# A change to a kernel

A Trainium2 kernel in raw Bass for eight cores. Each change is traced through the code before it is run; then its result is given, and at the end why.

## The inputs

From the reference program:

~~~python
D_MODEL = 1024
BATCH = 8
SEQ = 4096
DEPTH = 1
DA_HEADS = 4
DA_V_DIM = D_MODEL // (2 * DA_HEADS)
DA_HEAD_DIM = DA_V_DIM // 2
A_QK = DA_HEADS * 2 * DA_HEAD_DIM
A_V = DA_HEADS * DA_V_DIM
Q_BLOCK = 128
GLA_HEADS = 4
GLA_DV = D_MODEL // (2 * GLA_HEADS)
GLA_DK = GLA_DV // 2
B_QK = GLA_HEADS * GLA_DK
B_V = GLA_HEADS * GLA_DV
GLA_GATE_RANK = 16
GLA_TAU = 16.0
GLA_CHUNK = 64
RMS_EPS = 1e-6
SPLITS = (A_QK, A_QK, A_V, A_V,
          B_QK, B_QK, B_V, B_V, GLA_GATE_RANK,
          D_MODEL, D_MODEL)
D_IN = sum(SPLITS)
kernel_name = 'hybrid_diffattn_gla_gated_merge'
def setup_inputs(seed: int = 0) -> dict:
    key = jax.random.key(seed)
    ks = jax.random.split(key, 16)
    L = DEPTH
    nrm = jax.random.normal
    f32 = jnp.float32
    return {
        'x': nrm(ks[0], (BATCH, SEQ, D_MODEL), f32),
        'g_pre': 1.0 + 0.05 * nrm(ks[1], (L, D_MODEL), f32),
        'w_in': nrm(ks[2], (L, D_MODEL, D_IN), f32) * D_MODEL ** -0.5,
        'lam_q1': 0.1 * nrm(ks[3], (L, DA_HEAD_DIM), f32),
        'lam_k1': 0.1 * nrm(ks[4], (L, DA_HEAD_DIM), f32),
        'lam_q2': 0.1 * nrm(ks[5], (L, DA_HEAD_DIM), f32),
        'lam_k2': 0.1 * nrm(ks[6], (L, DA_HEAD_DIM), f32),
        'g_sub_a': 1.0 + 0.05 * nrm(ks[7], (L, DA_V_DIM), f32),
        'w_alpha': nrm(ks[8], (L, GLA_GATE_RANK, B_QK), f32) * GLA_GATE_RANK ** -0.5,
        'b_alpha': 0.1 * nrm(ks[9], (L, B_QK), f32),
        'g_sub_b': 1.0 + 0.05 * nrm(ks[10], (L, GLA_DV), f32),
        'w_up_a': nrm(ks[11], (L, A_V, D_MODEL), f32) * A_V ** -0.5,
        'w_up_b': nrm(ks[12], (L, B_V, D_MODEL), f32) * B_V ** -0.5,
        'w_out': nrm(ks[13], (L, D_MODEL, D_MODEL), f32) * D_MODEL ** -0.5,
        'g_post': 1.0 + 0.05 * nrm(ks[14], (L, D_MODEL), f32),
    }
~~~

## The kernel

This version passes the check below. Parts that the changes do not touch are left out, as marked.

~~~python
import math
from contextlib import ExitStack
import numpy as np
import ml_dtypes
import concourse.bass as bass
import concourse.mybir as mybir
from concourse.bass_utils import run_bass_kernel_spmd
F32 = mybir.dt.float32
BF16 = mybir.dt.bfloat16
AF = mybir.ActivationFunctionType
ALU = mybir.AluOpType
AX = mybir.AxisListType
S = 4096
# ... lines 14 to 23 left out
NSLOT = 7
# ... lines 25 to 83 left out
def schedule():
# ... lines 85 to 271 left out
    def core_units(t, k, gap, scrap):
        none = (gap, lambda: None)
        core = [step(0.0, "g_decay", t, 0), bstep(0.6 * k, "g_khat", t), none]
        for s in range(4):
            core += [bstep(0.3 * k, "g_at", t, s)]
            core += [step(0.0, "g_ew1", t, s - 1, scrap)] if s >= 1 else [none]
            core += [bstep(0.6 * k, "g_o", t, s)]
# ... lines 279 to 327 left out
    def u_f(t):
# ... lines 329 to 334 left out
        for s in range(4):
            for hh in range(2):
                u = chain(8, lambda lo, hi, *b, s=s, hh=hh: put("wo", t, s, hh, st["i"], lo, hi, *b),
                          lambda *b, s=s, hh=hh: put("wo_out", t, s, hh, *b))
                if s == 0 and hh == 0:
                    u = before(u, lambda: st.update(i=[acquire(f"WO{i}") for i in range(4)]))
                if hh == 0:
# ... lines 342 to 344 left out
                if hh == (0 if t == LAST else 1) and s > 0:
# ... lines 346 to 491 left out
            while units and done[0] + 0.5 * units[0][0] <= target:
                c, f = units.pop(0)
                f()
                done[0] += c
                if c > 0:
                    run_post()
        i = 0
        for h in range(4):
            for kb in range(0, 4 * t + 4, 2):
                if prev:
                    pv(*prev[0])
                    run_post()
                pump(total * (i + 0.8) / nsteps)
                if prev:
                    pv(*prev[1])
                scores(t, h, kb)
                run_post()
                i += 2
                pump(total * i / nsteps)
                prev = [(t, h, kb), (t, h, kb + 1)]
        run_units(units)
        if t == 0:
            put("constants", 2)
            x_limit(len(XROWS))
    pv(*prev[0])
    pv(*prev[1])
    body = last_e[1]
    for _, f in body[0:4] + [bstep(0.4, "g_tr", LAST, 3)] + body[4:] + u_f(LAST):
        f()
        run_post()
    return plan
DMA_SEMS = ([f"stg{i}" for i in range(NSTG)] + [f"w_store{i}" for i in range(NSLOT)] + [f"w_load{i}" for i in range(NSLOT)]
            + [f"const{i}" for i in range(3)] + [f"x{i}" for i in range(8)] + [f"out{i}" for i in range(3)])
# ... lines 525 to 531 stand in the diff
    def inc(self, ins, sem, *events, by=1):
        ins.then_inc(self.sems[sem], by)
        self.count[sem] = self.count.get(sem, 0) + by
        for e in events:
            assert e not in self.value, e
            self.value[e] = (sem, self.count[sem])
    def at(self, event):
        return self.known[event] if self.known else ("act_out", 1)
class Queue:
    def __init__(self, engine, counts):
        self.engine = engine
        self.counts = counts
        self.held = {}
    def wait_ge(self, *event):
        sem, value = self.counts.at(event)
        if self.held.get(sem, 0) < value:
            self.engine.wait_ge(self.counts.sems[sem], value)
            self.held[sem] = value
    def on(self, ins, *event):
        sem, value = self.counts.at(event)
        if self.held.get(sem, 0) < value:
            ins._wait_ge(self.counts.sems[sem], value)
            self.held[sem] = value
        return ins
def _build(known=None):
    nc = bass.Bass("TRN2", target_bir_lowering=False)
    def din(name, shape, dt=F32):
        return nc.dram_tensor(name, shape, dt, kind="ExternalInput").ap()
    x = din("x", [S, D])
    w_in = din("w_in", [D, DIN])
    w_up_a = din("w_up_a", [512, D])
    w_up_b = din("w_up_b", [512, D])
    w_out = din("w_out", [D, D])
# ... lines 565 to 575 left out
    C = Counts(known)
    inc = C.inc
    plan = schedule()
    with ExitStack() as es:
        def SB(name, shape, dt):
            return es.enter_context(nc.sbuf_tensor("sb_" + name, shape, dt))
        def PSM(name, shape, dt):
            return es.enter_context(nc.psum_tensor("ps_" + name, shape, dt))
        KT = SB("KT", [128, 4, S], BF16)
        V = SB("V", [128, 4 * NT, 4, 130], BF16)
# ... lines 586 to 605 left out
        PT = [SB(f"PT{i}", [128, 2, 512], BF16) for i in range(2)]
# ... lines 607 to 611 left out
        state = SB("state", [128, 2, 128], F32)
        stbf = SB("stbf", [128, 2, 128], BF16)
# ... lines 614 to 633 left out
        ssz = SB("ssz", [128, 64], F32)
        rsz = SB("rsz", [128, 32], F32)
# ... lines 636 to 644 left out
        BANK = {n: PSM(n, [128, 512], F32) for n in ("q0", "q1", "q2", "f0", "f1", "oa0", "oa1", "oa2")}
        poa = [BANK[f"oa{i}"] for i in range(3)]
        tmpo_h = tmpo[:].rearrange("p (a m) c -> p a m c", m=2)
        V_rows = V[:].rearrange("p a b c -> p (a b c)")
        XBUF = ([xb[i][:] for i in range(3)] + [scr[:, 2 * i:2 * i + 2, :].rearrange("p a b -> p (a b)") for i in range(3)]
                + [tmpo[:].rearrange("p a b -> p (a b)"), V_rows[:, 28 * 520:28 * 520 + 2048].bitcast(F32)])
        STG = ([KT[:, i // 2, 2048 + (i % 2) * 1024:2048 + (i % 2 + 1) * 1024].bitcast(F32) for i in range(8)]
               + [V_rows[:, 16 * 520 + i * 1024:16 * 520 + (i + 1) * 1024].bitcast(F32) for i in range(8)])
        def gate_buf(nm, t, jj, own):
            src = hT[(t + 1) % 2][:].rearrange("p a b -> p (a b)").bitcast(F32).rearrange("p (a b) -> p a b", a=4) if own else scr
            return src[:, (0 if nm == "a" else 2) + jj % 2, :]
        def z_buf(s):
            zp = 2 * ((s + 2) % 3)
            return scr[:, zp:zp + 2, :]
        for nm in ENGINE_SEMS + DMA_SEMS:
            C.sems[nm] = es.enter_context(nc.semaphore(nm))
        block = es.enter_context(nc.Block())
        def bview(b):
            return BANK[b][:, :].bitcast(BF16).rearrange("p (k c) -> p k c", c=128)
        def conv_by(n):
            return "act" if n % 2 == 1 else "dve"
        def conv_io(i, part, half, n_stage):
            kind = PIECES[LOADS[i][0]][0]
            base = wring[:, i % NSLOT, :]
            src = STG[n_stage % NSTG]
            if kind == "fm":
                kc = 2 * part + half
                return base[:, kc * 256:(kc + 1) * 256], src[:, half * 256:(half + 1) * 256], smalls[:, kc:kc + 1]
            dst = base[:, part * 512:(part + 1) * 512]
            if kind == "tm":
                kc = 4 * PIECES[LOADS[i][0]][2] + part
                return dst, src, smalls[:, kc:kc + 1]
            if kind == "up":
                return dst, src, lams[:, 6 + part // 2:7 + part // 2]
            return dst, src, None
        def tensor_program(engine):
            pe = Queue(engine, C)
# ... lines 682 to 687 stand in the diff
                    return
                for c in convs_of(i)[part]:
                    pe.wait_ge("conv", c)
            def fm(key, t, jj, i, lo, hi, b, n):
                if lo == 0:
                    bank_free(b, n)
                    for s in range(4):
                        pe.wait_ge("hT", 4 * t + s)
                for k in range(lo, hi):
                    weights(i, k // 2)
                    c = k * 256 + jj * 128
                    mm = engine.matmul(out=BANK[b][:, :], lhsT=wring[:, i % NSLOT, c:c + 128], rhs=hT[t % 2][:, k, :], start=k == 0,
                                       stop=k == 7)
                if hi == 8:
                    inc(mm, "pe_group", ("full", b, n), ("mm",) + key)
            def tm(key, t, s, i0, i1, lo, hi, b, n):
                if lo == 0:
                    bank_free(b, n)
                    pe.wait_ge("hT", 4 * t + s)
                for k in range(lo, hi):
                    i, kk = (i0, i1)[k // 4], k % 4
                    weights(i, kk)
                    mm = engine.matmul(out=BANK[b][:, :], lhsT=hT[t % 2][:, k, s * 128:(s + 1) * 128],
                                       rhs=wring[:, i % NSLOT, kk * 512:(kk + 1) * 512], start=k == 0, stop=k == 7)
                if hi == 8:
                    inc(mm, "pe_group", ("full", b, n), ("mm",) + key)
            def up(nm, t, jj, i, b, n):
                bank_free(b, n)
                j = jj % 2
                if nm == "b":
                    pe.wait_ge("gbT", t, 3)
                for k in range(4):
                    if nm == "a":
# ... lines 721 to 724 left out
                    mm = engine.matmul(out=BANK[b][:, :], lhsT=wring[:, i % NSLOT, c:c + 128], rhs=src[:, k, :], start=k == 0, stop=k == 3)
                inc(mm, "pe_group", ("full", b, n), ("mm", "u" + nm, t, jj))
            def wo(t, s, hh, i4, lo, hi, b, n):
                if lo == 0:
                    bank_free(b, n)
                for k in range(lo, hi):
                    pe.wait_ge("yT", t, k)
                    i = i4[k // 2]
                    weights(i, (k % 2) * 2 + hh)
                    c = (k % 2) * 1024 + hh * 512
                    mm = engine.matmul(out=BANK[b][:, :], lhsT=yT[:, k, s * 128:(s + 1) * 128], rhs=wring[:, i % NSLOT, c:c + 512],
                                       start=k == 0, stop=k == 7)
                if hi == 8:
                    inc(mm, "pe_group", ("full", b, n), ("mm", "wo", t, s, hh))
            def lr(t, lo, hi, b, n):
# ... lines 740 to 744 left out
                for k in range(lo, hi):
                    g, half = k % 4, k // 4
                    mm = engine.matmul(out=BANK[b][32 * g:32 * g + 32, :], lhsT=wlr[:, 2 * g + half, :], rhs=hT[t % 2][:, 2 * g + half, :],
                                       start=half == 0, stop=half == 1)
                if hi == 8:
                    inc(mm, "pe_group", ("full", b, n))
            def alpha(t, c, b, n):
                bank_free(b, n)
                pe.wait_ge("lrT", t)
                mm = engine.matmul(out=BANK[b][:, :], lhsT=walpha[:, c * 128:(c + 1) * 128], rhs=lrT, start=True, stop=True)
                inc(mm, "pe_group", ("full", b, n))
            def a_tr(g, b, n):
# ... lines 757 to 761 left out
                for kc in range(8):
                    mm = engine.transpose(out=v[:, kc, :], in_=hb[g % 2][:, kc * 128:(kc + 1) * 128], identity=ident[:])
                inc(mm, "pe_group", ("full", b, n), ("mm", "a_tr", g))
            def scores(t, h, kb, todo):
                for k, m, b, n in todo:
# ... lines 767 to 771 left out
                    mm = engine.matmul(out=BANK[b][:, c0:512], lhsT=KT[64 * m:64 * m + 64, h, k * 128:(k + 1) * 128],
                                       rhs=QT[t % 2][64 * m:64 * m + 64, h, c0:512], start=True, stop=True)
                    if r < 0:
                        inc(mm, "pe_scores", ("full", b, n))
                for k, m, b, n in todo:
                    r = k - 4 * t
                    if r >= 0:
                        pe.wait_ge("const", 1)
                        mm = engine.matmul(out=BANK[b][:, 128 * r:128 * r + 128], lhsT=ident[:, :], rhs=negm[:, :], start=False, stop=True,
                                           skip_group_check=True)
                        inc(mm, "pe_scores", ("full", b, n))
            def pv(t, h, kb):
# ... lines 784 to 786 left out
                for m in range(2):
                    pe.wait_ge("P", t, h, kb, m)
                    for a in range(max(r, 0), 4):
# ... lines 790 to 793 left out
                        mm = engine.matmul(out=poa[bank][:, lo:lo + 129], lhsT=PT[kb % 2][:, m, a * 128:(a + 1) * 128], rhs=V[:, kb, h, 0:129],
                                           start=kb == 0 and i in (0, 4, 6), stop=False, skip_group_check=True)
                        if r >= 1 and i == (2, 5, 7)[r - 1]:
                            inc(mm, "pe_heads", ("heads", t, h, r - 1))
            def p4(t, h, b, n):
                bank_free(b, n)
                pe.wait_ge("gtA", t, h)
                v = bview(b)
                for a in range(4):
                    mm = engine.transpose(out=v[:, a, :], in_=gtA[h % 2][:, a, :], identity=ident[:])
                inc(mm, "pe_group", ("full", b, n))
            def g_khat(t, b, n):
                bank_free(b, n)
                pe.wait_ge("khT", t, 1)
                v = bview(b)
                for s in range(4):
                    for c in range(2):
                        mm = engine.transpose(out=v[:, c * 4 + s, :], in_=khT[:, c, s * 128:(s + 1) * 128], identity=ident[:])
                inc(mm, "pe_group", ("full", b, n))
            def g_at(t, s, b, n):
                bank_free(b, n)
                pe.wait_ge("khT", t, 1)
                for c in range(2):
                    mm = engine.matmul(out=BANK[b][:, c * 256:(c + 1) * 256], lhsT=ktT[:, c, s * 128:(s + 1) * 128],
                                       rhs=qtT[:, c, :, s * 128:(s + 1) * 128], start=True, stop=True)
                inc(mm, "pe_group", ("full", b, n))
            def g_o(t, s, b, n):
                bank_free(b, n)
                if (t, s) == (0, 0):
                    pe.wait_ge("clear")
                else:
                    pe.wait_ge("stbf", t if s > 0 else t - 1, (s - 1) % 4)
                for hd in range(4):
                    c, hh = hd // 2, hd % 2
                    sl = slice(hd * 128, (hd + 1) * 128)
# ... lines 829 to 835 stand in the diff
                for c in range(2):
                    for hh in range(2):
                        hd = 2 * c + hh
                        mm = engine.matmul(out=BANK[b][64 * hh:64 * hh + 64, c * 128:(c + 1) * 128], lhsT=khat[:, s, c, 64 * hh:64 * hh + 64],
                                           rhs=vb[:, s, hd * 128:(hd + 1) * 128], start=True, stop=True)
                inc(mm, "pe_group", ("full", b, n))
            def g_tr(t, s, b, n):
                bank_free(b, n)
                pe.wait_ge("gtB", t, s)
                v = bview(b)
                for hd in range(4):
                    mm = engine.transpose(out=v[:, hd, :], in_=gtB[:, hd, :], identity=ident[:])
                inc(mm, "pe_group", ("full", b, n))
            does = {"fm": fm, "tm": tm, "up": up, "wo": wo, "lr": lr, "alpha": alpha, "a_tr": a_tr, "scores": scores, "pv": pv, "p4": p4,
                    "g_khat": g_khat, "g_at": g_at, "g_o": g_o, "g_s": g_s, "g_tr": g_tr}
            for name, *args in plan:
                if name in does:
                    does[name](*args)
        def scalar_program(engine):
            act = Queue(engine, C)
            def setup():
                ins = act.on(engine.activation(out=lams[:, 2:4], in_=lams[:, 0:2], func=AF.Exp), "lam_sums")
                inc(ins, "act_out", ("lam_exps",))
            def conv(i, part, half, n_stage, n):
                if conv_by(n) != "act":
                    return
                dst, src, sc = conv_io(i, part, half, n_stage)
                if i >= NSLOT:
                    act.wait_ge("mm", *last_group(i - NSLOT))
                    if FIRST[LOADS[i - NSLOT][0]] == i - NSLOT:
                        act.wait_ge("w_store", i - NSLOT)
                if PIECES[LOADS[i][0]][0] == "up":
                    act.wait_ge("setup")
# ... lines 869 to 871 left out
                inc(ins, "act_out", ("conv", n))
            def a_stat(g, i, k):
                if g >= 8:
                    act.wait_ge("mm", "a_tr", g - 2)
# ... lines 876 to 879 left out
                inc(ins, "act_out", ("ss", g))
            def a_tr(g, b, n):
                if g % 2 == 1:
                    ins = act.on(engine.activation(out=hT[g // 4 % 2][:, :, (g % 4) * 128:(g % 4 + 1) * 128], in_=bview(b), func=AF.Copy),
                                 "full", b, n)
                    inc(ins, "act_out", ("free", b, n), ("hT", g))
            def silu(kind, t, s, b, n):
# ... lines 887 to 892 left out
                ins = act.on(engine.activation(out=ztmp[:], in_=BANK[b][:, :], func=AF.Tanh, scale=0.5), "full", b, n)
                inc(ins, "act_out", ("tanh", kind, t, s))
# ... lines 895 to 897 left out
                silu("zb", t, s, b, n)
            def alpha(t, c, b, n):
                if t == 0:
                    act.wait_ge("setup")
                    act.wait_ge("x_done", 3)
                else:
                    act.wait_ge("out", t - 1, 1)
                ins = act.on(engine.activation(out=gl[c], in_=BANK[b][:, :], func=AF.Exp, scale=-1.0, bias=nbal[:, c:c + 1]), "full", b, n)
                inc(ins, "act_out", ("free", b, n), ("gl_exp", t, c))
            def soft(t):
                for c in range(2):
                    ins = act.on(engine.activation(out=gl[c], in_=gl[c], func=AF.Ln, bias=1.0, scale=1.0), "gl_exp", t, c)
                    inc(ins, "act_out", ("gl", t, c))
            def decay(t, c):
                if t == 0:
                    act.wait_ge("x_done", 5)
                else:
                    act.wait_ge("out", t - 1, 3)
                ins = act.on(engine.activation(out=eb[c], in_=cum[c], func=AF.Exp, scale=-1.0 / 16.0), "cum", t, c)
                inc(ins, "act_out", ("eb", t, c))
                ins = act.on(engine.activation(out=cum[c], in_=cum[c], func=AF.Exp, scale=1.0 / 16.0), "eb", t, c)
                inc(ins, "act_out", ("ecum", t, c))
            def gate_out(t, nm, jj, own, b, n):
                if own and jj >= 4 or not own and jj >= (6 if t == LAST else 2):
                    act.wait_ge("yT", t, jj - (4 if t == LAST else 2))
                elif not own:
                    act.wait_ge("khT", t, 1)
                    if t > 0:
                        act.wait_ge("g_ew1", t, 3)
                ins = act.on(engine.activation(out=gate_buf(nm, t, jj, own), in_=BANK[b][:, :], func=AF.Tanh, scale=0.5), "full", b, n)
                inc(ins, "act_out", ("free", b, n), ("gate", nm, t, jj))
            def wo_out(t, s, hh, b, n):
                i = 2 * (4 * t + s) + hh
# ... lines 931 to 937 stand in the diff
                    c0 = 0 if r < 0 else 128 * r
                    ins = act.on(engine.activation(out=PT[k % 2][:, m, c0:512], in_=BANK[b][:, c0:512], func=AF.Exp,
                                                   bias=SLOPES[h] * (128.0 * r - 129.0), scale=1.0), "full", b, n)
                    inc(ins, "act_exp", ("free", b, n), ("P", t, h, k, m))
            does = {"setup": setup, "conv": conv, "a_stat": a_stat, "a_tr": a_tr, "za_out": za_out, "zb_out": zb_out, "alpha": alpha,
                    "soft": soft, "decay": decay, "gate_out": gate_out, "wo_out": wo_out, "scores": scores}
            for name, *args in plan:
                if name in does:
                    does[name](*args)
        def vector_program(engine):
            dve = Queue(engine, C)
            def ones(part):
                lo, hi = ((0, 16), (16, 28), (28, 32))[part]
                if part == 1:
                    dve.wait_ge("conv", NCONV - 1)
                for hd in range(4):
                    ins = engine.tensor_copy(out=V[:, lo:hi, hd, 128], in_=eft[:, hd:hd + 1].to_broadcast([128, hi - lo]))
                inc(ins, "dve_out", ("ones", part))
            def setup():
                dve.wait_ge("const", 1)
                dve.wait_ge("clear")
                engine.tensor_tensor(out=lamt[:, 0:64], in0=lamv_st[:, 0:64], in1=lamv_st[:, 64:128], op=ALU.mult)
                ins = engine.tensor_tensor(out=lamt[:, 64:128], in0=lamv_st[:, 128:192], in1=lamv_st[:, 192:256], op=ALU.mult)
                inc(ins, "dve_out", ("lam_products",))
                ins = dve.on(engine.reduce_sum(out=lams[:, 0:2], in_=lamt.rearrange("p (a b) -> p a b", a=2), axis=AX.X), "lam_products")
                inc(ins, "dve_out", ("lam_sums",))
                ins = dve.on(engine.tensor_tensor(out=lams[:, 4:5], in0=lams[:, 3:4], in1=lams[:, 2:3], op=ALU.subtract), "lam_exps")
                inc(ins, "dve_out", ("lam_diff",))
                ins = dve.on(engine.tensor_scalar(out=lams[:, 4:5], in0=lams[:, 4:5], scalar1=-LAM_INIT, scalar2=None, op0=ALU.add), "lam_diff")
                inc(ins, "dve_out", ("lam",))
                engine.tensor_scalar(out=nbal[:], in0=smalls[:, 10:12], scalar1=-1.0, scalar2=None, op0=ALU.mult)
                for c, f in ((0, (1.0 - LAM_INIT) * 0.5), (1, 0.5)):
                    engine.tensor_scalar(out=lams[:, 6 + c:7 + c], in0=smalls[:, 8 + c:9 + c], scalar1=f, scalar2=None, op0=ALU.mult)
                engine.tensor_copy(out=walpha[:], in_=walpha_st)
                ins = engine.tensor_tensor(out=wlr[:], in0=wlr_st, in1=smalls[:, 0:8].unsqueeze(2).to_broadcast([128, 8, 32]), op=ALU.mult)
                inc(ins, "dve_out", ("setup",))
                ones(0)
            def conv(i, part, half, n_stage, n):
# ... lines 976 to 978 left out
                if i >= NSLOT:
                    dve.wait_ge("mm", *last_group(i - NSLOT))
                    if FIRST[LOADS[i - NSLOT][0]] == i - NSLOT:
                        dve.wait_ge("w_store", i - NSLOT)
                if sc is None:
                    ins = engine.tensor_scalar(out=dst, in0=src, scalar1=0.5, scalar2=None, op0=ALU.mult)
                else:
                    dve.wait_ge("const", 0)
                    ins = engine.tensor_scalar(out=dst, in0=src, scalar1=sc, scalar2=1.0, op0=ALU.mult, op1=ALU.mult)
                inc(dve.on(ins, "staged", n_stage), "dve_out", ("conv", n))
            def a_stat(g, i, k):
                ins = dve.on(engine.tensor_scalar(out=rs[:, g:g + 1], in0=ss[:, g:g + 1], scalar1=1.0 / D, scalar2=EPS, op0=ALU.mult,
                                                  op1=ALU.add), "ss", g)
                inc(ins, "dve_out", ("rs", g))
            def a_norm(g, i, k):
                if g >= 2:
                    dve.wait_ge("mm", "a_tr", g - 2)
                dve.wait_ge("x", i)
                ins = dve.on(engine.tensor_scalar(out=hb[g % 2][:], in0=XBUF[k], scalar1=rstd[:, g:g + 1], scalar2=None, op0=ALU.mult),
                             "rstd", g)
                inc(ins, "dve_out", ("hb", g), ("x_done", i))
            def a_tr(g, b, n):
                if g % 2 == 0:
                    ins = dve.on(engine.tensor_copy(out=hT[g // 4 % 2][:, :, (g % 4) * 128:(g % 4 + 1) * 128], in_=bview(b)), "full", b, n)
                    inc(ins, "dve_out", ("free", b, n), ("hT", g))
            def q_out(t, j, b, n):
                ins = dve.on(engine.tensor_scalar(out=QT[t % 2][:, j, :], in0=BANK[b][:, :], scalar1=0.125, scalar2=None, op0=ALU.mult),
                             "full", b, n)
                inc(ins, "dve_out", ("free", b, n), ("QT", t, j))
            def k_out(t, j, b, n):
                ins = dve.on(engine.tensor_copy(out=KT[:, j, t * T:(t + 1) * T], in_=BANK[b][:, :]), "full", b, n)
                inc(ins, "dve_out", ("free", b, n), ("KT", t, j))
            def v_out(t, s, b, n):
# ... lines 1012 to 1014 left out
                ins = dve.on(engine.tensor_tensor(out=V[:, g, :, 0:128], in0=BANK[b][:, :].rearrange("p (h c) -> p h c", c=128),
                                                  in1=eft[:, :].unsqueeze(2).to_broadcast([128, 4, 128]), op=ALU.mult), "full", b, n)
                inc(ins, "dve_out", ("free", b, n), ("V", g))
            def silu(kind, dst, t, s, b, n):
                ins = dve.on(engine.scalar_tensor_tensor(out=dst[:, s, :], in0=ztmp[:], scalar=1.0, in1=BANK[b][:, :], op0=ALU.add,
                                                         op1=ALU.mult), "tanh", kind, t, s)
                inc(ins, "dve_out", ("free", b, n), ("sz", kind, t, s))
# ... lines 1022 to 1027 left out
            def lr_out(t, b, n):
                ins = dve.on(engine.tensor_copy(out=lrT, in_=BANK[b][:, :]), "full", b, n)
                inc(ins, "dve_out", ("free", b, n), ("lrT", t))
            def scan(t, c):
# ... lines 1032 to 1035 left out
                ins = dve.on(engine.tensor_tensor_scan(out=cum[c], data0=rmask[:, :], data1=gl[c], initial=0.0, op0=ALU.mult, op1=ALU.add),
                             "gl", t, c)
                inc(ins, "dve_out", ("cum", t, c))
            def decay2(t):
# ... lines 1040 to 1042 left out
                inc(ins, "dve_out", ("eblast", t))
            def vb_out(t, s, b, n):
                ins = dve.on(engine.tensor_copy(out=vb[:, s, :], in_=BANK[b][:, :]), "full", b, n)
                inc(ins, "dve_out", ("free", b, n), ("vb", t, s))
            def qkb_out(t, j, b, n):
                c = j % 2
                if (t, j) == (0, 0):
                    dve.wait_ge("clear")
                if j < 2:
                    for hh in range(2):
                        r = slice(64 * hh, 64 * hh + 64)
                        ins = dve.on(engine.scalar_tensor_tensor(out=qtT[r, c, hh, :], in0=BANK[b][r, :], scalar=0.125, in1=eb[c][r, :],
                                                                 op0=ALU.mult, op1=ALU.mult), "full", b, n)
                    inc(ins, "dve_out", ("free", b, n))
                else:
                    dve.wait_ge("ecum", t, c)
                    dve.on(engine.tensor_tensor(out=ktT[:, c, :], in0=BANK[b][:, :], in1=cum[c], op=ALU.mult), "full", b, n)
                    ins = dve.on(engine.tensor_tensor(out=khT[:, c, :], in0=BANK[b][:, :], in1=gl[c], op=ALU.mult), "kdecay", t, c)
                    inc(ins, "dve_out", ("free", b, n), ("khT", t, c))
            def g_khat(t, b, n):
                ins = dve.on(engine.tensor_copy(out=khat[:].rearrange("p s c j -> p c s j"), in_=bview(b).rearrange("p (c s) j -> p c s j", c=2)),
                             "full", b, n)
                inc(ins, "dve_out", ("free", b, n), ("khat", t))
            def g_at(t, s, b, n):
                if (t, s) == (0, 0):
                    dve.wait_ge("const", 1)
                if t == 0 and s > 0:
                    dve.wait_ge("o_sums", s - 1)
                ins = dve.on(engine.tensor_tensor(out=ATs[:], in0=BANK[b][:, :].rearrange("p (h q) -> p h q", h=4),
                                                  in1=tri[:].unsqueeze(1).to_broadcast([128, 4, 128]), op=ALU.mult), "full", b, n)
                inc(ins, "dve_out", ("free", b, n), ("ATs", t, s))
            def g_o(t, s, b, n):
                if s >= 2:
                    dve.wait_ge("gtB", t, s - 2)
                ins = dve.on(engine.tensor_copy(out=eb[s % 2], in_=BANK[b][:, :]), "full", b, n)
# ... lines 1078 to 1088 stand in the diff
                o = eb[s % 2]
                for hd in range(4):
                    i = s * 4 + hd
                    ins = dve.on(engine.scalar_tensor_tensor(out=ATs[:, hd, :], in0=o[:, hd * 128:(hd + 1) * 128], scalar=1.0,
                                                             in1=o[:, hd * 128:(hd + 1) * 128], op0=ALU.mult, op1=ALU.mult,
                                                             accum_out=ssb[:, i:i + 1]), "o", t, s)
                inc(ins, "dve_out", ("o_sums", s))
            def g_ew1(t, s, scrap):
                sl = slice(s * 4, (s + 1) * 4)
                if scrap:
                    ins = dve.on(engine.reduce_sum(out=ssb[:, sl], in_=scr[:, 2 + s % 2, :].rearrange("p (h c) -> p h c", h=4), axis=AX.X),
                                 "o_squares", t, s)
                    inc(ins, "dve_out", ("g_ew1", t, s))
                    ready = ("g_ew1", t, s)
                else:
                    ready = ("o_sums", s)
                ins = dve.on(engine.tensor_scalar(out=rsb[:, sl], in0=ssb[:, sl], scalar1=1.0 / 128, scalar2=EPS, op0=ALU.mult, op1=ALU.add),
                             *ready)
                inc(ins, "dve_out", ("rsb", t, s), *([] if scrap else [("g_ew1", t, s)]))
            def g_tr(t, s, b, n):
                ins = dve.on(engine.tensor_copy(out=gbT[:, :, s * 128:(s + 1) * 128], in_=bview(b)[:, 0:4, :]), "full", b, n)
                inc(ins, "dve_out", ("free", b, n), ("gbT", t, s))
            def up_out(nm, t, jj, own, b, n):
                dve.wait_ge("gate", nm, t, jj)
                g = gate_buf(nm, t, jj, own)
                ins = dve.on(engine.scalar_tensor_tensor(out=g, in0=g, scalar=1.0, in1=BANK[b][:, :], op0=ALU.add, op1=ALU.mult), "full", b, n)
                inc(ins, "dve_out", ("free", b, n), ("up", nm, t, jj))
            def wo_out(t, s, hh, b, n):
                if s == 3:
                    dve.wait_ge("out", t, 0)
# ... lines 1119 to 1129 stand in the diff
                inc(ins, "dve_out", ("rsz", g))
            def fin(t, s, i, k):
                g = 4 * t + s
                dve.wait_ge("x", i)
                dve.wait_ge("z", t, s, 1)
                for hh in range(2):
                    z = z_buf(s)[:, hh, :]
                    ins = dve.on(engine.scalar_tensor_tensor(out=z, in0=z, scalar=rstdz[:, g:g + 1], in1=XBUF[k][:, hh * 512:(hh + 1) * 512],
                                                             op0=ALU.mult, op1=ALU.add), "rstdz", g)
                inc(ins, "dve_out", ("fin", t, s), ("x_done", i))
            def evac(t, h, bank):
                n = 3 if bank < 2 else 2
                i0 = 3 * bank
                src = poa[bank][:, 0:n * 130].rearrange("p (i c) -> p i c", c=130)
                ins = dve.on(engine.reciprocal(out=rz[:, i0:i0 + n], in_=src[:, :, 128]), "heads", t, h, bank)
                inc(ins, "dve_out", ("rz", t, h, bank))
                dve.wait_ge("rz", t, h, bank)
                for m in range(2):
                    first = (i0 + m) % 2
                    k = len(range(first, n, 2))
                    rows, sums = slice(i0 + first, i0 + n, 2), rz[:, i0 + first:i0 + n:2].unsqueeze(2).to_broadcast([128, k, 128])
                    if m == 0:
                        engine.tensor_tensor(out=tmpo[:, rows, :], in0=src[:, first:n:2, 0:128], in1=sums, op=ALU.mult)
                    else:
                        ins = engine.scalar_tensor_tensor(out=tmpo[:, rows, :], in0=src[:, first:n:2, 0:128], scalar=lams[:, 4:5], in1=sums,
                                                          op0=ALU.mult, op1=ALU.mult)
                inc(ins, "dve_out", ("free", bank, 4 * t + h), ("tmpo", t, h, bank))
            def p2r(t, h):
                c4 = slice(h * 4, h * 4 + 4)
                ins = dve.on(engine.reduce_sum(out=ssa[:, c4], in_=tmpo[:, 0:4, :], axis=AX.X), "oa_squares", t, h)
                inc(ins, "dve_out", ("ssa", t, h))
                ins = dve.on(engine.tensor_scalar(out=rsa[:, c4], in0=ssa[:, c4], scalar1=1.0 / 128, scalar2=EPS, op0=ALU.mult, op1=ALU.add),
                             "ssa", t, h)
                inc(ins, "dve_out", ("rsa", t, h))
            def p4(t, h, b, n):
                ins = dve.on(engine.tensor_copy(out=gaT[t % 2][:, h, :].rearrange("p (a q) -> p a q", a=4), in_=bview(b)[:, 0:4, :]),
                             "full", b, n)
                inc(ins, "dve_out", ("free", b, n), ("gaT", t, h))
            does = {"ones": ones, "setup": setup, "conv": conv, "a_stat": a_stat, "a_norm": a_norm, "a_tr": a_tr, "q_out": q_out,
                    "k_out": k_out, "v_out": v_out, "za_out": za_out, "zb_out": zb_out, "lr_out": lr_out, "scan": scan, "decay2": decay2,
                    "vb_out": vb_out, "qkb_out": qkb_out, "g_khat": g_khat, "g_at": g_at, "g_o": g_o, "g_s": g_s, "g_ew": g_ew,
                    "g_ew1": g_ew1, "g_tr": g_tr, "up_out": up_out, "wo_out": wo_out, "f_stat": f_stat, "fin": fin, "evac": evac,
                    "p2r": p2r, "p4": p4}
            for name, *args in plan:
                if name in does:
                    does[name](*args)
        def pool_program(engine):
            pool = Queue(engine, C)
            def clear():
                engine.memset(lams[:, 5:6], -0.5)
                engine.memset(state[:], 0.0)
                engine.memset(qtT[:], 0.0)
                inc(engine.memset(stbf[:], 0.0), "pool_out", ("clear",))
            def a_stat(g, i, k):
                if g == 0:
                    pool.wait_ge("clear")
                ins = pool.on(engine.tensor_tensor(out=rstd[:, g:g + 1], in0=rs[:, g:g + 1], in1=lams[:, 5:6], op=ALU.pow), "rs", g)
                inc(ins, "pool_out", ("rstd", g))
            def decay2(t):
                for c in range(2):
                    pool.wait_ge("ecum", t, c)
                    ins = pool.on(engine.tensor_tensor(out=gl[c].rearrange("p (s j) -> p s j", j=128),
                                                       in0=cum[c].rearrange("p (s j) -> p s j", j=128),
                                                       in1=eblast[:, c, :].unsqueeze(2).to_broadcast([128, 4, 128]), op=ALU.mult),
                                  "eblast", t)
# ... lines 1195 to 1201 stand in the diff
            def g_ew(t, s, scrap):
                if not scrap:
                    return
                o = eb[s % 2]
                if s < 2:
                    pool.wait_ge("khT", t, 1)
                else:
                    pool.wait_ge("g_ew1", t, s - 2)
                ins = pool.on(engine.tensor_tensor(out=scr[:, 2 + s % 2, :], in0=o, in1=o, op=ALU.mult), "o", t, s)
                inc(ins, "pool_out", ("o_squares", t, s))
            def g_ew1(t, s, scrap):
                sl = slice(s * 4, (s + 1) * 4)
                ins = pool.on(engine.tensor_tensor(out=rstdb[:, sl], in0=rsb[:, sl], in1=lams[:, 5:6].to_broadcast([128, 4]), op=ALU.pow),
                              "rsb", t, s)
                inc(ins, "pool_out", ("rstdb", t, s))
            def g_ew2(t, s):
                o = eb[s % 2].rearrange("p (h c) -> p h c", h=4)
                sl = slice(s * 4, (s + 1) * 4)
                pool.wait_ge("sz", "zb", t, s)
                if s > 0:
                    pool.wait_ge("gbT", t, s - 1)
                elif t > 0:
                    pool.wait_ge("gbT", t - 1, 3)
                ins = pool.on(engine.tensor_tensor(out=o, in0=o, in1=rstdb[:, sl].unsqueeze(2).to_broadcast([128, 4, 128]), op=ALU.mult),
                              "rstdb", t, s)
                inc(ins, "pool_out", ("o_normed", t, s))
                ins = pool.on(engine.tensor_tensor(out=gtB[:], in0=o, in1=szB[:, s, :].rearrange("p (h c) -> p h c", h=4), op=ALU.mult),
                              "o_normed", t, s)
                inc(ins, "pool_out", ("gtB", t, s))
            def up_out(nm, t, jj, own, b, n):
                if nm == "b":
                    pool.wait_ge("up", "a", t, jj)
                    ins = pool.on(engine.tensor_tensor(out=yT[:, jj, :], in0=gate_buf("a", t, jj, own), in1=gate_buf("b", t, jj, own),
                                                       op=ALU.add), "up", "b", t, jj)
                    inc(ins, "pool_out", ("yT", t, jj))
            def f_stat(t, s):
                g = 4 * t + s
                ins = pool.on(engine.tensor_tensor(out=rstdz[:, g:g + 1], in0=rsz[:, g:g + 1], in1=lams[:, 5:6], op=ALU.pow), "rsz", g)
                inc(ins, "pool_out", ("rstdz", g))
            def p1(t, h):
                if 4 * t + h > 0:
                    pool.wait_ge("gtA", t if h else t - 1, (h - 1) % 4)
                ins = pool.on(engine.tensor_tensor(out=oaf[:], in0=tmpo_h[:, :, 0, :], in1=tmpo_h[:, :, 1, :], op=ALU.add), "tmpo", t, h, 2)
                inc(ins, "pool_out", ("oaf", t, h))
            def p2(t, h):
                ins = pool.on(engine.tensor_tensor(out=tmpo[:, 0:4, :], in0=oaf[:], in1=oaf[:], op=ALU.mult), "oaf", t, h)
# ... lines 1248 to 1253 left out
            def p3(t, h):
                c4 = slice(h * 4, h * 4 + 4)
                ins = pool.on(engine.tensor_tensor(out=oaf[:], in0=oaf[:], in1=rstda[:, c4].unsqueeze(2).to_broadcast([128, 4, 128]),
                                                   op=ALU.mult), "rstda", t, h)
# ... lines 1258 to 1261 left out
                ins = pool.on(engine.tensor_tensor(out=gtA[h % 2][:], in0=oaf[:], in1=szA[:, :, h * 128:(h + 1) * 128], op=ALU.mult),
# ... lines 1263 to 1269 left out
        def sync_program(engine):
            sp = Queue(engine, C)
# ... lines 1272 to 1286 left out
            def stage_load(i, part, n):
# ... lines 1288 to 1303 left out
                else:
                    kc, hh = 2 * place + part // 2, part % 2
                    src = w_out[kc * 128:(kc + 1) * 128, hh * 512:(hh + 1) * 512]
# ... lines 1307 to 1311 left out
            def w_load(i):
# ... lines 1313 to 1315 left out
                ins = sp.on(engine.dma_start(out=wring[:, i % NSLOT, :], in_=wsc[PID[LOADS[i][0]]]), "mm", *last_group(i - NSLOT))
# ... lines 1317 to 1336 left out
    return nc, C.value
# ... lines 1338 to 1384 left out
~~~

## The check

Each version is built for the chip and then run in the instruction-level simulator with its race detector on. The run must end, and the outputs must be finite and agree with the reference within bounds. A version can fail by a data race, a semaphore race, a deadlock, NaN or inf, wrong values, a read of memory that it has not written, or a refusal by the build. The simulator fills memory that was never written with NaN and refuses most reads of bytes that still belong to an earlier tile.

## Change 1, to the kernel above

~~~diff
--- before.py
+++ after.py
@@ -525,7 +525,7 @@
 ENGINE_SEMS = ["pe_group", "pe_scores", "pe_heads", "act_exp", "act_out", "dve_out", "pool_out"]
 class Counts:
     def __init__(self, known):
-        self.known = known
+        self.known = known or {}
         self.value = {}
         self.count = {}
         self.sems = {}
@@ -682,6 +682,8 @@
             def bank_free(b, n):
                 if n > 0:
                     pe.wait_ge("free", b, n - 1)
+                    if ("squared", b, n - 1) in C.known:
+                        pe.wait_ge("squared", b, n - 1)
             def weights(i, part):
                 if FIRST[LOADS[i][0]] != i:
                     pe.wait_ge("w_load", i)
@@ -829,7 +831,7 @@
                     engine.matmul(out=BANK[b][:, sl], lhsT=qtT[:, c, hh, s * 128:(s + 1) * 128], rhs=stbf[:, c, :], start=True, stop=False)
                     pe.wait_ge("ATs", t, s)
                     mm = engine.matmul(out=BANK[b][:, sl], lhsT=ATs[:, hd, :], rhs=vb[:, s, sl], start=False, stop=True)
-                inc(mm, "pe_group", ("full", b, n))
+                inc(mm, "pe_group", ("full", b, n), ("mm", "g_o", t, s))
             def g_s(t, s, b, n):
                 bank_free(b, n)
                 pe.wait_ge("khat", t)
@@ -931,7 +933,7 @@
                 if i > 0:
                     act.wait_ge("ssz", (i - 1) // 8, (i - 1) // 2 % 4, (i - 1) % 2)
                 ins = act.on(engine.activation(out=junk[:, :], in_=BANK[b][:, :], func=AF.Square, accum_out=ssz[:, i:i + 1]), "full", b, n)
-                inc(ins, "act_out", ("ssz", t, s, hh))
+                inc(ins, "act_out", ("squared", b, n), ("ssz", t, s, hh))
             def scores(t, h, kb, todo):
                 for k, m, b, n in todo:
                     r = k - 4 * t
@@ -1078,11 +1080,12 @@
                 inc(ins, "dve_out", ("free", b, n), ("o", t, s))
             def g_s(t, s, b, n):
                 dve.wait_ge("sdecay", t, s)
-                ins = dve.on(engine.tensor_tensor(out=state[:], in0=state[:], in1=BANK[b][:, 0:256].rearrange("p (c v) -> p c v", c=2),
-                                                  op=ALU.add), "full", b, n)
+                add = BANK[b][:, 0:256].rearrange("p (c v) -> p c v", c=2)
+                dve.wait_ge("mm", "g_o", t, s)
+                ins = dve.on(engine.tensor_tensor(out=stbf[:], in0=state[:], in1=add, op=ALU.add), "full", b, n)
+                inc(ins, "dve_out", ("stbf", t, s))
+                ins = dve.on(engine.tensor_tensor(out=state[:], in0=state[:], in1=add, op=ALU.add), "stbf", t, s)
                 inc(ins, "dve_out", ("free", b, n), ("state", t, s))
-                ins = dve.on(engine.tensor_copy(out=stbf[:], in_=state[:]), "state", t, s)
-                inc(ins, "dve_out", ("stbf", t, s))
             def g_ew(t, s, scrap):
                 if scrap:
                     return
@@ -1119,11 +1122,12 @@
                 if t == 0 and s == 0:
                     dve.wait_ge("const", 2)
                 ins = dve.on(engine.tensor_tensor(out=z_buf(s)[:, hh, :], in0=BANK[b][:, :], in1=gpost[:, hh * 512:(hh + 1) * 512],
-                                                  op=ALU.mult), "ssz", t, s, hh)
+                                                  op=ALU.mult), "full", b, n)
                 inc(ins, "dve_out", ("free", b, n), ("z", t, s, hh))
             def f_stat(t, s):
                 g = 4 * t + s
-                ins = engine.tensor_tensor(out=rsz[:, g:g + 1], in0=ssz[:, 2 * g:2 * g + 1], in1=ssz[:, 2 * g + 1:2 * g + 2], op=ALU.add)
+                ins = dve.on(engine.tensor_tensor(out=rsz[:, g:g + 1], in0=ssz[:, 2 * g:2 * g + 1], in1=ssz[:, 2 * g + 1:2 * g + 2], op=ALU.add),
+                             "ssz", t, s, 1)
                 inc(ins, "dve_out", ("rsz_sum", g))
                 ins = dve.on(engine.tensor_scalar(out=rsz[:, g:g + 1], in0=rsz[:, g:g + 1], scalar1=1.0 / D, scalar2=EPS, op0=ALU.mult,
                                                   op1=ALU.add), "rsz_sum", g)
@@ -1195,7 +1199,7 @@
                     inc(ins, "pool_out", ("kdecay", t, c))
             def g_decay(t, s):
                 if (t, s) != (0, 0):
-                    pool.wait_ge("stbf", t if s > 0 else t - 1, (s - 1) % 4)
+                    pool.wait_ge("state", t if s > 0 else t - 1, (s - 1) % 4)
                 ins = pool.on(engine.tensor_tensor(out=state[:], in0=state[:], in1=eblast[:, :, s:s + 1].to_broadcast([128, 2, 128]),
                                                    op=ALU.mult), "eblast", t)
                 inc(ins, "pool_out", ("sdecay", t, s))
~~~

### Trace

1. The hunks in order.
 - `Counts.__init__`: `known or {}` replaces `known`.
 - `bank_free`: an added PE wait on `("squared", b, n - 1)` when that event is in `C.known`.
 - PE `g_o`: its `pe_group` increment also names `("mm", "g_o", t, s)`.
 - ACT `wo_out`: its `act_out` increment also names `("squared", b, n)`.
 - DVE `g_s`: `stbf` (BF16) is now computed directly from `state` and the PSUM bank; then `state` is updated; the events change order.
 - DVE `wo_out`: the wait of the multiply changes from `"ssz", t, s, hh` to `"full", b, n`.
 - DVE `f_stat`: the sum of two `ssz` columns gains a wait on `"ssz", t, s, 1`.
 - Pool `g_decay`: waits for `"state"` in place of `"stbf"`.

2. `Counts`. On a build without known values, `self.known` is `{}`, which is false, so `at` still returns `("act_out", 1)`. The test `("squared", b, n - 1) in C.known` then runs on an empty dict instead of on None. On a build with known values the dict is filled. Waits do not alter `self.count`, so both builds give the same event values. This hunk closes.

3. New event names. Could `assert e not in self.value` fire? `("mm", "g_o", t, s)` is formed once per plan entry of `g_o`, and `("squared", b, n)` once per group of a bank. The increments stay one per instruction, so no count shifts. Two names on one increment are already used by `fm`. No collision arises among the printed names.

4. `g_s`, with t=0, s=0. DVE waits for `sdecay` (Pool has scaled `state`), then for `("mm","g_o",0,0)`, then for `full` of its own bank. The first add writes `stbf`. Could PE still be reading `stbf` as `rhs` in `g_o`? The last matmul of `g_o` carries the increment, and the Trainium skill's TensorE page states that MATMULs start and complete in program order, so all four reads have ended. That read closes.
 The second add is `dve.on(..., "stbf", t, s)`: it waits for the first add's completion before overwriting `state`, so the first add's read is safe. It reads the same bank again; `free` is attached to this second read, so PE cannot overwrite the bank before it.

5. `g_s`, next trip, s=1. Pool `g_decay(0,1)` waits `"state", 0, 0`, the later of the two DVE increments, so it neither overtakes the read for `stbf` nor the write of `state`. PE `g_o(0,1)` waits `"stbf", 0, 0`, which now comes earlier; it reads only `stbf`. For t=1, s=0 the formula gives `(0, 3)` in both. Last trip: `g_decay(t,3)` waits `(t,2)`. Values: bf16(state + add) is what the copy produced from the fp32 sum, as DVE computes in fp32 internally. Operands: one PSUM input, one SBUF input, SBUF output, all legal on VectorE.

6. Could `g_s` deadlock? It waits for `g_o(t,s)` on PE, which waits for `ATs` from DVE `g_at(t,s)`, printed in `core_units` ahead of `g_o`. The line that places `g_s` is left out; the wait only asks what the order of stbf reads and writes already requires. No cycle is visible.

7. `f_stat`. It reads `ssz[:, 2g]` and `ssz[:, 2g+1]`, with g = 4t+s, written by ACT as `i = 2 * (4 * t + s) + hh`. The wait on `"ssz", t, s, 1` covers hh=1. For hh=0, ACT itself waits for the previous `ssz` before issuing the next Square, so hh=0 has finished too. With s=0: columns 0 and 1; with g=31: columns 62 and 63, inside the 64 columns. The removed wait's service to `f_stat` is thus replaced.

8. What else went with the `ssz` wait in DVE `wo_out`? The write to `z_buf(s)` goes to scr rows 4-5, 0-1, 2-3, 4-5 for s = 0 to 3. The gate buffers in `scr` are read by Pool before `yT`, and PE waits `yT` for all k before the last `wo` matmul, so `full` carries that order. For s=3 the wait on `"out", t, 0` remains. These writes stay ordered.

9. Bank reuse after `wo`. DVE posts `free` after its multiply and ACT posts `squared` after its Square. The next group calls `bank_free`, which waits for both. So PE does not overwrite under the Square in the printed callers `fm`, `tm`, `up`, `wo`, `alpha`, `p4` and the `g_*` functions. The calls in `lr`, `a_tr` and `scores` are left out.

10. The two readers of the bank itself. ACT `wo_out`: `activation(out=junk[:, :], in_=BANK[b][:, :], ...)` issues on `"full", b, n`. DVE `wo_out`: `tensor_tensor(..., in0=BANK[b][:, :], in1=gpost...)` now issues on `"full", b, n` as well. Take t=0, s=1, hh=0: both engines are released by the same `pe_group` value. Does any other line order them? ACT also waits for the preceding `ssz`; DVE waits `out` only at s=3 and `const` only at t=0, s=0. Neither waits for the other on this group; `squared` and `free` are taken by PE alone, afterwards.
 Both read all 512 columns on all 128 partitions, hence the same bank in every quadrant. The Trainium skill's PSUM page states that any two of TensorE, ScalarE and VectorE on one bank and quadrant at once is a `PSUM_COLLISION`, ScalarE read against VectorE read included, with readers mostly getting wrong data. The hardware does not arbitrate.

11. Does the old text show that the order mattered? Before, DVE waited for `"ssz", t, s, hh`, posted by the Square's completion, so the reads followed one another. In `silu`, DVE likewise waits for `tanh` before reading the bank. The pair in `wo_out` is the only one visible where ACT and DVE touch one bank unordered, repeated for every (t, s, hh).

12. Weighing. The recurrence, `f_stat`, slot reuse and event counts all close. What stands is the unordered ACT and DVE access of one PSUM bank in `wo_out`, met at the first `wo` group. If bank conflicts are judged only where one access writes, the change would go through, since the data are read-only and reuse is guarded. By the bank rule, the forecast is a PSUM bank conflict reported as a data race.

Verdict before the run: it fails with a data race (chance of passing: 34 in 100).

### Result

The version failed with a data race.

~~~text
PsumBankConflict: PSUM bank conflict (core 0): Activation READ(ps_f1) and the earlier DVE READ(ps_f1) both use PSUM bank 4, partitions 0-31, and nothing orders them: the earlier instruction is DVE instruction #299 and engine Activation is only synchronized with DVE instructions through #295.
Prior Instruction I-15192 : DVE TensorTensor wait:S[pe_group]>=110 out=[dt.float32@sb_scr_set+2048:[[3072, 128], [1, 512]]] in=[dt.float32@ps_f1_set:[[512, 128], [1, 512]], dt.float32@sb_gpost_set:[[1024, 128], [1, 512]]] op=AluOpType.mult  update:S[dve_out]++1
Current Instruction I-13245 : ACT Activation wait:S[pe_group]>=110 out=[dt.bfloat16@sb_junk_set:[[512, 128], [1, 512]], dt.float32@sb_ssz_set:[[64, 128], [1, 1]]] in=[dt.float32@ps_f1_set:[[512, 128], [1, 512]], 0, 1, 0] func=ActivationFunctionType.Square  update:S[act_out]++1
~~~

## Trying a fix

Step 10 found it. Both instructions wait only for `pe_group` 110 and read all of `ps_f1`, bank 4: the DVE multiply (#299) and the ACT Square, while Activation is synchronized with DVE only through #295. The output offset 2048 in `sb_scr` is row 1, so s=1, hh=1. The repair must order the pair: ACT waits for `z`, and `free` moves to the Square, the later reader.

~~~diff
--- before.py
+++ after.py
@@ -933,6 +933,7 @@
                 if i > 0:
                     act.wait_ge("ssz", (i - 1) // 8, (i - 1) // 2 % 4, (i - 1) % 2)
+                act.wait_ge("z", t, s, hh)
                 ins = act.on(engine.activation(out=junk[:, :], in_=BANK[b][:, :], func=AF.Square, accum_out=ssz[:, i:i + 1]), "full", b, n)
-                inc(ins, "act_out", ("squared", b, n), ("ssz", t, s, hh))
+                inc(ins, "act_out", ("free", b, n), ("squared", b, n), ("ssz", t, s, hh))
             def scores(t, h, kb, todo):
                 for k, m, b, n in todo:
@@ -1124,5 +1125,5 @@
                 ins = dve.on(engine.tensor_tensor(out=z_buf(s)[:, hh, :], in0=BANK[b][:, :], in1=gpost[:, hh * 512:(hh + 1) * 512],
                                                   op=ALU.mult), "full", b, n)
-                inc(ins, "dve_out", ("free", b, n), ("z", t, s, hh))
+                inc(ins, "dve_out", ("z", t, s, hh))
             def f_stat(t, s):
                 g = 4 * t + s
~~~

The Square now starts after the multiply has completed, and `free` follows both reads, so every PE caller that waits for `free` is covered, the left-out ones too. The multiply still does not wait for the Square. No increment is added, so counts stand. The new ACT wait could close a cycle at s=3, where DVE waits for `out`, but that needs only earlier plan entries. An early write of `z_buf` could still hide a second race. Chance of passing: 86 in 100.

The patched version passed the check.

The pass confirms that the pair is ordered and that the ACT wait closes no cycle in the simulator; the forecast's "needs only earlier plan entries" rested partly on left-out lines. The patch cures the fault, though it was not run on a chip. One reading made before the run was wrong: the reported pair is t=0, s=0, hh=0, not s=1, hh=1. The message prints the Square's output in `ssz` and the multiply's input `gpost` without an offset, so i=0 and hh=0, and both instructions wait for the same `pe_group` value. The offset 2048 in `sb_scr` therefore counts elements and names row 4, which is where `z_buf(0)` starts. The cause and the patch are the same for every (t, s, hh). It gives up the Square's start ahead of the multiply, so at s=3 the Square also follows `out`. The `squared` test in `bank_free` is now redundant: it names the same count as `free`.

## Why change 1 failed

The deciding rule is on the Trainium skill's PSUM page: two different engines may not use one bank and quadrant at once, two reads included. Before the change, the DVE wait on `"ssz", t, s, hh` kept the multiply behind the Square, and `free` therefore stood for both reads. On a chip the error and wrong values are to be expected where the two reads overlap (not run here).

The trace in hindsight. The forecast was right, and by the real cause: step 10 decided it, and the message bears out step 12's "met at the first `wo` group".

Step 12's doubt, whether conflicts are judged only where one access writes, is settled: READ against READ is reported.

The patched version keeps the new `g_s`, `g_decay`, `f_stat` and `Counts` hunks, so the closures of steps 2 to 6 agree with its pass in the simulator. Its multiply still waits for `"full"` and not for `ssz`, so the pass also agrees with step 7, where the new `f_stat` wait is what covers the last Square, and with step 8, where the writes to `z_buf(s)` do without the `ssz` wait. No run tested any of these hunks alone.

Step 6 rested on the left-out placing of `g_s`, and step 9 left `lr`, `a_tr` and `scores` open; both said so. In the patched version `free` follows both reads, so its pass does not show whether those callers would also have waited for `squared`. Step 8 argued from the gate buffers and the `out` wait alone; `scr` also holds entries of `XBUF` and the squares of Pool `g_ew`, which it did not weigh.

To carry over. When a wait on another engine's completion is replaced by a wait on the shared producer, check whether both engines then touch the same PSUM bank and quadrant with nothing else to order them, even if both only read; guarding the bank's next writer does not order them.
